# A change to a kernel

A Trainium2 kernel in Tile. Each change is traced through the code before it is run; then its result is given, and at the end why.

## The inputs

From the reference program:

~~~python
D_MODEL = 1024
BATCH = 1
SEQ = 128
DEPTH = 2
DEC_BATCH = 1
DEC_SEQ = 1024
PAST_LEN = 256
GRID_W = 64
N_MIXERS = 2
N_HYENA = (DEPTH + 1) // 2
N_MLA = DEPTH // 2
EPS = 1e-6
HY_WIDTH = D_MODEL
SHORT_CONV = 3
FILTER_BANDS = 16
FILTER_EMB = 1 + 2 * FILTER_BANDS
FILTER_HIDDEN = 64
FAST_DECAY_PCT = 0.3
SLOW_DECAY_PCT = 1.5
DECAY_TARGET = 1e-2
N_HEADS = 16
Q_LORA = 384
KV_LORA = 256
QK_NOPE = 64
QK_ROPE = 32
V_HEAD = 64
ROPE_THETA = 10000.0
Q_BLOCK = 128
MLA_IN = Q_LORA + KV_LORA + QK_ROPE + N_HEADS * V_HEAD
kernel_name = 'hybrid_hyena_mla_diffusion_step'
_drawn_inputs = setup_inputs
def setup_inputs(seed: int = 0) -> dict:
    key = jax.random.key(seed)
    ks = iter(jax.random.split(key, 40))
    f32 = jnp.float32
    def nrm(shape, s=1.0):
        return jax.random.normal(next(ks), shape, f32) * s
    D = D_MODEL
    return {
        'x_prompt': nrm((BATCH, SEQ, D)),
        'x_sample': nrm((DEC_BATCH, DEC_SEQ, D)),
        'cache_ckv': nrm((DEC_BATCH, N_MLA, PAST_LEN, KV_LORA)),
        'cache_kpe': nrm((DEC_BATCH, N_MLA, PAST_LEN, QK_ROPE)),
        'c': nrm((DEC_BATCH, D)),
        'c_ctx': nrm((D,)),
        'norm_w': 1.0 + nrm((DEPTH, D), 0.02),
        'ada_w': nrm((DEPTH, D, 3 * D), 0.5 * D ** -0.5),
        'ada_b': nrm((DEPTH, 3 * D), 0.02),
        'hy_w_in': nrm((N_HYENA, D, 4 * HY_WIDTH), D ** -0.5),
        'hy_conv_w': nrm((N_HYENA, SHORT_CONV, 3 * HY_WIDTH), 0.5),
        'hy_conv_b': nrm((N_HYENA, 3 * HY_WIDTH), 0.02),
        'hy_f_w1': nrm((N_HYENA, FILTER_EMB, FILTER_HIDDEN), FILTER_EMB ** -0.5),
        'hy_f_b1': nrm((N_HYENA, FILTER_HIDDEN), 0.02),
        'hy_f_freq': 1.0 + nrm((N_HYENA, FILTER_HIDDEN), 0.1),
        'hy_f_w2': nrm((N_HYENA, FILTER_HIDDEN, FILTER_HIDDEN), FILTER_HIDDEN ** -0.5),
        'hy_f_b2': nrm((N_HYENA, FILTER_HIDDEN), 0.02),
        'hy_f_w3': nrm((N_HYENA, FILTER_HIDDEN, 2 * HY_WIDTH), FILTER_HIDDEN ** -0.5),
        'hy_f_bias': nrm((N_HYENA, HY_WIDTH), 0.1),
        'hy_w_out': nrm((N_HYENA, HY_WIDTH, D), HY_WIDTH ** -0.5),
        'mla_w_in': nrm((N_MLA, D, MLA_IN), D ** -0.5),
        'mla_q_norm': 1.0 + nrm((N_MLA, Q_LORA), 0.02),
        'mla_w_qb': nrm((N_MLA, Q_LORA, N_HEADS * (QK_NOPE + QK_ROPE)), Q_LORA ** -0.5),
        'mla_kv_norm': 1.0 + nrm((N_MLA, KV_LORA), 0.02),
        'mla_w_kvb': nrm((N_MLA, KV_LORA, N_HEADS * (QK_NOPE + V_HEAD)), KV_LORA ** -0.5),
        'mla_w_o': nrm((N_MLA, N_HEADS * V_HEAD, D), (N_HEADS * V_HEAD) ** -0.5),
        'final_norm': 1.0 + nrm((D,), 0.02),
    }
def setup_inputs(seed=0):
    import zlib
    import numpy as np
    out = dict(_drawn_inputs(seed))
    spreads = {}
    factors = {'cache_ckv': 8.0,
     'cache_kpe': 8.0,
     'norm_w': 2.977,
     'hy_conv_b': 8.0,
     'hy_f_b1': 8.0,
     'hy_f_freq': 8.0,
     'hy_f_b2': 8.0,
     'hy_f_bias': 3.347,
     'mla_q_norm': 8.0,
     'mla_kv_norm': 7.321,
     'final_norm': 7.588}
    for name, (base, spread) in spreads.items():
        noise = np.random.default_rng([zlib.crc32(name.encode()), seed]).standard_normal(out[name].shape)
        drawn = base * np.exp(spread * noise) if base else spread * noise
        out[name] = __import__('jax').numpy.asarray(drawn.astype(out[name].dtype))
    for name, factor in factors.items():
        out[name] = (out[name] * factor).astype(out[name].dtype)
    return out
~~~

## The kernel

This version passes the check below. Parts that the changes do not touch are left out, as marked.

~~~python
import math
import numpy as np
import concourse.bacc as bacc
import concourse.bass as bass
import concourse.tile as tile
from concourse import mybir
from concourse.bass_utils import run_bass_kernel_spmd
F32 = mybir.dt.float32
F32R = mybir.dt.float32r
AF = mybir.ActivationFunctionType
ALU = mybir.AluOpType
AX = mybir.AxisListType
PSUM = bass.MemoryType.PSUM
DRAM = bass.MemoryType.DRAM
P = 128
D = 1024
# ... lines 17 to 26 left out
LAST = ()
# ... lines 28 to 31 left out
EV = lambda k, c: False
AK = 4, 2
K4B = 3
GB = 2
HP = ()
W_LO = "dve"
FK, FB, FN = 4, 1, 256
ORDER = """tm0 qm sm1 th0 tm1 sm0 tl0 fm qe sx1 th1 sm2 fx tm2 ql th2 a0 sx0 tm4 sx2 se2 sm3 se0 tl1 sm4 tl2 sx3 th4 se1 sm5 tm3 a1 th3 sx4 sx5 se5 tl4 se3
qm qe qm qm tl3 qe qe a2 r a4 ql a3 ql ql se4 ec et"""
AO = [int(s[1]) for s in ORDER.split() if s[0] == "a"]
# ... lines 42 to 48 stand in the diff
NT = 9
T = NT * P
EPS = 1e-6
NH = 16
QL, KVL, NOPE, ROPE, VH = 384, 256, 64, 32, 64
SCALE = 1.0 / math.sqrt(NOPE + ROPE)
RT = math.sqrt(0.5)
C1 = math.cos(math.pi / 8)
TN = math.tan(math.pi / 8)
TWO_PI = 2.0 * math.pi
# ... lines 59 to 63 left out
NK = 1408
C_COND, C_NORM, C_ADAB, C_CW, C_CB, C_QN, C_DC, C_FB = 0, 16, 32, 64, 136, 160, 163, 171
N_COLS = C_FB + 8
class K:
    def __init__(self, nc, tc, a):
        self.nc, self.tc, self.a = nc, tc, a
        self.V, self.S, self.G, self.PE = nc.vector, nc.scalar, nc.gpsimd, nc.tensor
    def pool(self, name, bufs=1, space=None, side=None):
        kw = {} if space is None else {"space": space}
        return self.tc.tile_pool(name=name, bufs=bufs, side=side, reuse_waits="tile", **kw)
    def hi(self, eng, out, src):
        if eng == "act":
            self.S.activation(out, src, AF.Copy)
        elif eng == "pool":
            self.G.tensor_scalar(out, src, 1.0, 0.0, ALU.mult, ALU.add)
        else:
            self.V.tensor_copy(out, src)
    def lo(self, eng, out, src, hi):
        e = self.V if eng == "dve" else self.G
        e.tensor_tensor(out, src, hi.bitcast(F32), ALU.subtract)
    def tt(self, out, x, y, op, eng=None):
        (eng or self.V).tensor_tensor(out, x, y, op)
    def stt(self, out, x, s, y, op1, op0=ALU.mult):
        self.V.scalar_tensor_tensor(out, x, s, y, op0, op1)
    def ada_chunk(self, layer, o, n, pool, ps, kk, bufs):
        pt = ps.tile([P, 512], F32, name="ada_ps", tag=self.ada_tag, bufs=self.nada)[:, 0:n]
# ... lines 90 to 101 left out
    def ada_turn(self, layer, m, o, n, ev, ps):
        pt = ps.tile([P, 512], F32, name="ada_ps", tag=self.ada_tag, bufs=self.nada)[:, 0:n]
# ... lines 104 to 107 left out
        bias = self.cols[:, c + b:c + e].unsqueeze(2).broadcast_to([P, e - b, 2])
# ... lines 109 to 115 left out
        pt = ps.tile([P, 512], F32, name="ada_ps", tag=self.ada_tag, bufs=self.nada)[:, 0:n]
        self.PE.matmul(pt[0:2, :], self.sel, ev, start=True, stop=True)
        row = pool.tile([2, n], F32, name="ada_row", tag="ada_row", bufs=1)
# ... lines 119 to 129 left out
        self.S.activation(junk, src, AF.Square, accum_out=ss)
        sd = pool.tile([P, 1], F32, name="sd_" + tag, tag="sd_" + tag)
        self.S.activation(sd, ss, AF.Sqrt, bias=self.eps, scale=1.0 / n)
# ... lines 133 to 135 left out
    def norm(self, xs, ys, pool, eng=None):
# ... lines 137 to 147 left out
        pt = ps.tile([P, 512], F32, name=tag, tag=tag, bufs=bufs)
# ... lines 149 to 194 left out
    def filters(self, pool, ps, hs):
# ... lines 196 to 214 left out
        top, low = slice(0, 64), slice(64, P)
# ... lines 216 to 221 left out
        pool, ps, hs = q["fpool"], q["ps"], q["hs"]
# ... lines 223 to 262 left out
        pt = ps.tile([P, 512], F32, name="sf_ps", tag="sf_ps", bufs=self.nsf)
# ... lines 264 to 267 left out
        tt, stt, A_, S_ = self.tt, self.stt, ALU.add, ALU.subtract
# ... lines 269 to 304 left out
    def dft_tile(self, k0, ab, q):
        pool, fh, fl = q["pool"], q["fch"], q["fcl"]
        hi = pool.tile([P, 3, 256], F32R, name="ab_hi")
        lo = pool.tile([P, 3, 256], F32R, name="ab_lo")
        self.hi("act", hi[:, 0:2], ab)
        self.lo("dve", lo[:, 0:2], ab, hi[:, 0:2])
        pt = q["ps"].tile([P, 2, 256], F32, name="df_ps", tag="df_ps", bufs=2)
# ... lines 312 to 392 left out
    def hyena_group(self, g, q):
        nc, pool, ps = self.nc, q["pool"], q["ps"]
# ... lines 395 to 398 left out
        q.update(E=E, O=O, SP=SP, T=Tt, g=g)
# ... lines 400 to 411 left out
        pt = ps.tile([P, 512], F32, name="sf_ps", tag="sf_ps", bufs=self.nsf)
        self.PE.transpose(pt[:, 0:P], v[:, 1025:1153], self.ident)
        self.S.copy(SP[:, 0:P], pt[:, 0:P])
        def emit(k0, ab):
            pt = self.dft_tile(k0, ab, q)
            pr = pool.tile([P, 2, P], F32, name="pr_o")
# ... lines 418 to 423 left out
        pt = ps.tile([P, 2, 256], F32, name="df_ps", tag="df_ps", bufs=2)
# ... lines 425 to 430 left out
        pp = pool.tile([P, 2, P], F32, name="pr_p", bufs=1)
        self.product(pt, True, q, pp)
        nc.sync.dma_start(q["PP"][g], pp)
    def gate_group(self, g, q, y=None):
        nc = self.nc
        x0 = self.conv_in(g, q)
        gt = q["early"].tile([P, 1153], F32, name="cv", bufs=3)
# ... lines 438 to 453 left out
    def load_const(self, pool, name, n, stage, tag="cst", step=256, queue=None, bufs=2):
# ... lines 455 to 459 left out
        hi = pool.tile([P, n], F32R, name=name + "_h", bufs=1)
        lo = pool.tile([P, n], F32R, name=name + "_l", bufs=1)
# ... lines 462 to 468 left out
    def inverse(self, g, q):
        nc, pool, ps = self.nc, q["pool"], q["ps"]
# ... lines 471 to 485 left out
        tt, stt = self.tt, self.stt
# ... lines 487 to 493 left out
        def two(t, i, j):
# ... lines 495 to 517 left out
        pt = ps.tile([P, 2, 256], F32, name="iv_ps", tag="iv_ps", bufs=3)
# ... lines 519 to 527 left out
        self.tt(y, y, xg, ALU.mult, self.G if g in YG else None)
    def load_w(self, src, pool, ncol, tag, bufs, raw_bufs=2, hi_eng="act", lo_eng="dve", lo_bufs=None, step=2, tag_raw="w_raw", size=None, stage=None):
        kt = src.shape[1]
        size = size or ncol
        h = pool.tile([P, kt, size], F32R, name=tag + "_h", tag=tag + "_h", bufs=bufs)[:, :, 0:ncol]
        l = pool.tile([P, kt, size], F32R, name=tag + "_l", tag=tag + "_l", bufs=lo_bufs or bufs)[:, :, 0:ncol]
        for k in range(0, kt, step):
            n = min(step, kt - k)
            raw = (stage or pool).tile([P, step, size], F32, name=tag_raw, tag=tag_raw, bufs=raw_bufs)[:, :, 0:ncol]
            self.nc.sync.dma_start(raw[:, :n], src[:, k:k + n, :])
            self.hi(hi_eng, h[:, k:k + n], raw[:, :n])
            self.lo(lo_eng, l[:, k:k + n], raw[:, :n], h[:, k:k + n])
        return h, l
# ... lines 541 to 544 left out
    def run(self):
        nc, tc, a = self.nc, self.tc, self.a
        with tc.tile_pool(name="small", bufs=1) as small, tc.tile_pool(name="dram", bufs=1, space=DRAM) as dr:
# ... lines 548 to 567 left out
    def hyena(self):
        nc, a, dr = self.nc, self.a, self.dr
# ... lines 570 to 574 left out
        hy = tc.alloc_tile_pool(name="hy", bufs=1, side="left", reuse_waits="tile")
        early = tc.alloc_tile_pool(name="early", bufs=1, side="left", reuse_waits="tile")
        ips = tc.alloc_tile_pool(name="ips", bufs=1, space=PSUM, reuse_waits="tile")
        self.hT, self.lT = hT, lT = [], []
        for c in range(3):
            hT.append(hy.tile([P, 8, 384], F32R, name=f"hT{c}"))
            lT.append(hy.tile([P, 8, 384], F32R, name=f"lT{c}"))
# ... lines 582 to 589 left out
        with self.pool("hsp", side="right") as hp:
            hs = hp.tile([P, T], F32R, name="hs")
            q.update(hs=hs)
            with self.pool("fp", 2, side="right") as fp, self.pool("ap", side="right") as ap, \
# ... lines 594 to 613 left out
                pts = [[ips.tile([P, 384], F32, name="ip_ps", tag="ip_ps", bufs=3) for _ in range(3)],
                       [ps.tile([P, 512], F32, name="sf_ps", tag="sf_ps", bufs=3)[:, 0:384] for _ in range(3)]]
                A = self.small.tile([P, 8, 2], F32, name="ada_A0")
                B = m0[:, 0:8, :]
# ... lines 618 to 669 left out
        with self.pool("pc", side="right") as pc, self.pool("pb1", 1, side="right") as pool, \
# ... lines 671 to 678 left out
            last = q["dft"][LAST] if LAST else q["last"]
# ... lines 680 to 712 left out
        lh = tc.alloc_tile_pool(name="lh", bufs=1, side="left", reuse_waits="tile")
        lhh, lhl = [], []
        for g in range(8):
            lhh.append(lh.tile([P, T], F32R, name=f"lhh{g}"))
            lhl.append(lh.tile([P, T], F32R, name=f"lhl{g}"))
# ... lines 718 to 721 left out
        A = self.small.tile([P, 8, 2], F32, name="ada_A1")
        self.ada_mod(1, m1, A, slice(0, 8))
        return lh, lhh, lhl, wp, wo, gd, (A, m1[:, 0:8, :])
    def w_out(self, px, wp, ps, lhh, lhl, wo, gd, A, B):
        nc, a = self.nc, self.a
        wo.append(self.load_w(a["w_out"][1], px, 512, "wo1", 1, raw_bufs=WRB, step=1))
        gb = self.load_gate(px, gd, "gb0")
        for tiles in WT:
            xs = [self.load_x(px, t, XB) for t in tiles]
            for h in range(2):
                o = slice(512 * h, 512 * h + 512)
                for x, t in zip(xs, tiles):
                    pt = ps.tile([P, 512], F32, name="wo_ps", tag="wo_ps", bufs=4)
                    self.mm3(pt, lhh, lhl, slice(P * t, P * t + P), *wo[h], 8)
                    tm = px.tile([P, 512], F32, name="wo_t", tag="wo_t", bufs=1)
                    self.tt(tm, pt, gb[:, 1 if t == 8 else 0, o], ALU.mult)
                    self.tt(x[:, o], x[:, o], tm, ALU.add, self.G)
            for x, t in zip(xs, tiles):
                nc.sync.dma_start(self.x1d[t], x)
            for i in range(0, len(tiles), 2):
                self.norm_mod(xs[i:i + 2], tiles[i:i + 2], px, ps, A, B, lhh, lhl)
    def split_t(self, ps, srcs, o, hT, lT, k, scale=None):
        n = len(srcs) * P
        pt = ps.tile([P, 512], F32, name="nm_ps", tag="nm_ps", bufs=3)
        for i, s in enumerate(srcs):
            self.PE.transpose(pt[:, P * i:P * i + P], s, self.ident)
        h, l = hT[:, k, o:o + n], lT[:, k, o:o + n]
        if scale is None:
            self.hi("act", h, pt[:, :n])
            self.lo("dve", l, pt[:, :n], h)
        else:
            self.S.activation(h, pt[:, :n], AF.Copy, scale=scale)
            self.V.scalar_tensor_tensor(l, pt[:, :n], scale, h.bitcast(F32), ALU.mult, ALU.subtract)
    def mla(self, lh, hT, lT, wp, wo, gd, AB):
        tc, dr = self.tc, self.dr
        GD = [dr.tile([P, T], F32, name=f"gate{k}") for k in range(8)]
        OG = [dr.tile([P, T], F32, name=f"og{k}") for k in range(8)]
        with self.pool("mcs", space=PSUM) as ps:
            with self.pool("wox", side="right") as px:
                self.w_out(px, wp, ps, hT, lT, wo, gd[0], *AB)
                self.mla_gate(0, px, ps, hT, lT, GD, 1)
# ... lines 763 to 789 stand in the diff
                    self.lo("dve", l, pt[:, :P * n], h)
                for h in range(1, 4):
                    self.mla_gate(h, wpool, ps, hT, lT, GD, 2)
                    if h == 1:
                        self.load_kq(m, "wk", 0, "act", "dve")
                        self.load_kq(m, "wq", 0, "act", "dve")
            lh.release()
            with self.pool("at") as at:
                self.attend(at, m)
                k4p.release()
                with self.pool("aw") as pool:
                    m["pool"] = pool
                    for last in self.attention(m):
                        if last:
                            wkq.release()
                            md.release()
                            e = self.out_load()
                    self.out_t(OG, e["pool"], ((0, 512),), *e["o"], "pool", "pool")
            self.mla_out(ps, OG, e, gd[1])
            e["pool"].release()
    def mla_in(self, pool, wpool, ps, hT, lT, m):
        nc, a = self.nc, self.a
        qnh, qnl, ckh, ckl, kp = m["qnh"], m["qnl"], m["ckh"], m["ckl"], m["kp"]
        qkv = pool.tile([P, NT, 672], F32, name="qkv", bufs=1)
        for h in range(2):
            wh, wl = self.load_w(a["wm_a"][h], wpool, 336, "wm", 2, raw_bufs=2, step=1, tag_raw="wm_raw")
            for t in range(NT):
                pt = ps.tile([P, 512], F32, name="wo_ps", tag="wo_ps", bufs=4)
                self.mm3(pt[:, :336], hT, lT, slice(P * t, P * t + P), wh, wl, 8)
                self.S.copy(qkv[:, t, 336 * h:336 * h + 336], pt[:, :336])
        kvr = pool.tile([P, KVL], F32, name="kvr", bufs=1)
        nc.sync.dma_start(kvr, a["kv_norm"].partition_broadcast(P))
        rt = pool.tile([P, 2, 8, ROPE], F32, name="rope_k", bufs=1)
        nc.sync.dma_start(rt, a["rope_k"])
        rq, ck = [], []
        for t in range(NT):
            r = self.rstd(pool, qkv[:, t, 0:QL], QL, "q")
            self.V.tensor_scalar(qkv[:, t, 0:QL], qkv[:, t, 0:QL], r, None, ALU.mult)
# ... lines 828 to 831 left out
        nc.sync.dma_start(a["s_kpe"], qkv[:, 8, QL + KVL:672])
        for g in range(3):
# ... lines 834 to 837 left out
            for k in range(2):
                self.split_t(ps, [qkv[:, t, QL + P * k:QL + P * k + P] for t in tiles],
                             512 * g if g < 2 else 1280, ckh, ckl, k)
        cc = pool.tile([P, 2, KVL], F32, name="c_ckv", bufs=1)
        nc.sync.dma_start(cc, a["c_ckv"].rearrange("(t p) c -> p t c", p=P))
        for k in range(2):
            self.split_t(ps, [cc[:, t, P * k:P * k + P] for t in range(2)], 1024, ckh, ckl, k)
        nc.sync.dma_start(kp[:, 8:10, :], a["c_kpe"].rearrange("(t p) c -> p t c", p=P))
        self.V.tensor_copy(kp[:, 10, :], qkv[:, 8, QL + KVL:672])
        x = qkv[:, 0:8, QL + KVL:672]
        t1 = pool.tile([P, 8, ROPE], F32, name="rk1", bufs=1)
        t2 = pool.tile([P, 8, ROPE], F32, name="rk2", bufs=1)
        self.tt(t1, x, rt[:, 0], ALU.mult)
        for o in (0, 16):
            for s in range(2):
                d, f = o + 8 * s, o + 8 * (1 - s)
                self.tt(t2[:, :, d:d + 8], x[:, :, f:f + 8], rt[:, 1, :, d:d + 8], ALU.mult)
        self.tt(kp[:, 0:8, :], t1, t2, ALU.add)
    def mla_gate(self, h, pool, ps, hT, lT, GD, bufs):
        wh, wl = self.load_w(self.a["wm_g"][h], pool, 256, "wm", bufs, raw_bufs=2, step=1, tag_raw="wm_raw",
                             size=336 if h else 256)
        for o in range(0, T, 384):
            for i in range(2):
                w = slice(P * i, P * i + P)
                pt = ps.tile([P, 512], F32, name="wo_ps", tag="wo_ps", bufs=4)[:, :384]
                for k in range(8):
                    for s, (a, b) in enumerate(((wh, hT), (wl, hT), (wh, lT))):
                        self.PE.matmul(pt, a[:, k, w], b[k][:, o:o + 384], start=s == 0 and k == 0, stop=s == 2 and k == 7)
                g = pool.tile([P, 384], F32, name="gsil", bufs=GB)
                self.S.activation(g, pt, AF.Silu)
                (self.nc.sync if h else self.nc.scalar).dma_start(GD[2 * h + i][:, o:o + 384], g)
    def attend(self, at, m):
# ... lines 870 to 887 stand in the diff
    def proj(self, m, w, kt, o, xh, xl, xo, n):
        pt = m["ps"].tile([P, 512], F32, name=PJ[0], tag=PJ[0], bufs=PJ[1])
        c = slice(xo, xo + n)
        wh, wl = w
        for s, (x, y) in enumerate(((wh, xh), (wl, xh), (wh, xl))):
# ... lines 893 to 917 stand in the diff
        pt = m["ps"].tile([P, 512], F32, name=VJ[0], tag=VJ[0], bufs=VJ[1])
        for s, (x, w) in enumerate(((ckh, wh), (ckh, wl), (ckl, wh))):
            for k in range(2):
                self.PE.matmul(pt[:, :256], x[:, k, P * t:P * t + P], w[:, k, 256:512], start=s == 0 and k == 0, stop=s == 2 and k == 1)
        yield
        pv = pt[:, :256].rearrange("p (j d) -> p j d", d=VH)
        self.hi("act", V[:, t, :, 0:VH], pv)
# ... lines 925 to 949 stand in the diff
        order = (0, 2, 1, 3)
        def start(n):
# ... lines 952 to 967 stand in the diff
                    pass
        m["fin"] = None
# ... lines 970 to 980 stand in the diff
            for G in range(4):
                for ci in range(4):
                    yield G == 3 and ci == 3
                    todo = [[], [], [], []]
                    nxt = None
                    if ci < 3 or G < 3:
                        nxt, work = start(4 * G + ci + 1)
                        for x, w in zip(QX[ci], work):
                            todo[x].append(w)
                    if ci == 3 and G < 3:
                        for x in (1, 3):
                            todo[x] += [self.k_proj(m, x // 2, b) for b in range(3)]
                    if ci == 2:
                        pp = self.prompt(m, nxt)
                    for x in PX[ci]:
# ... lines 996 to 1001 stand in the diff
                            self.load_kq(m, ("wk", "wq")[x // 3], G + 1, "pool", "pool")
                        u = nx
                    cur = nxt
                if G < 3:
                    now(self.v_proj(m, t) for t in range(11))
        self.finish(m, "fm")
        self.finish(m, "fx")
    def steps(self, m, u, nx):
        begun = [[], []]
        def begin():
            w = u["todo"].pop(0)
# ... lines 1013 to 1015 left out
            begun[0].append(w)
        def go_on(part):
            if begun[part]:
                w = begun[part].pop(0)
                next(w, None)
                if part == 0:
                    begun[1].append(w)
        for s in ORDER.split():
# ... lines 1024 to 1028 left out
            elif not u:
                pass
            elif what[0] != "q":
                self.step(m, u, what, n)
            elif what != "qm":
                go_on(int(what == "ql"))
            elif u["todo"]:
                begin()
        if nx:
            sm = nx["sm"]
            for b in (1, 2):
                self.tt(sm[:, :, 0], sm[:, :, 0], sm[:, :, b], ALU.add, self.G)
        while u and (u["todo"] or any(begun)):
# ... lines 1042 to 1044 left out
    def step(self, m, u, what, n):
        pool, ps, gt, j = m["pool"], m["ps"], u["gt"], u["j"]
        if what == "tm":
            pt = ps.tile([P, 512], F32, name="nm_ps", tag="nm_ps", bufs=3)
            for i in range(4):
                self.PE.transpose(pt[:, P * i:P * i + P], u["p"][i % 2][n // 2][:, P * (2 * (n % 2) + i // 2):P * (2 * (n % 2) + i // 2) + P], self.ident)
            u[n] = [pt] + [pool.tile([P, 512], F32R, name="pt_" + x, bufs=PTN) for x in "hl"]
        elif what == "th":
            self.hi("act", u[n][1], u[n][0])
        elif what == "tl":
            self.lo("dve", u[n][2], u[n][0], u[n][1])
        elif what == "a":
            first, final = AO[0], AO[-1]
            if n == first:
                u["po"] = ps.tile([P, 512], F32, name="av_ps", tag="av_ps", bufs=1)
            for s in range(2):
                for e in range(2):
                    self.PE.matmul(u["po"][:, :256], m["V"][:, 2 * n + e, j, :], u[n][1 + s][:, 256 * e:256 * e + 256],
                                   start=n == first and e + s == 0, stop=n == final and e + s == 2)
        elif what == "r":
            if not u["odd"]:
                m["rr"] = pool.tile([P, 2, P], F32, name="rr", bufs=2)
            r = u["sm"][:, :, 3:4]
            self.V.reciprocal(r, u["sm"][:, :, 0:1])
            self.G.tensor_copy(m["rr"][:, :, VH * u["odd"]:VH * u["odd"] + VH], r.broadcast_to([P, 2, VH]))
        elif what == "ec":
            if not u["odd"]:
                m["ot"], m["ov"] = (pool.tile([P, 256], F32, name=n, bufs=1) for n in ("ot", "ov"))
            self.half(m["ov"], u["po"][:, :256], u["odd"])
# ... lines 1074 to 1080 stand in the diff
        x, y = slice(64, 128), slice(0, 64)
        if not odd:
            x, y = y, x
        self.S.copy(ov[x], po[y])
    def halves(self, out, po, ov, odd):
        x = slice(64, 128) if odd else slice(0, 64)
        self.tt(out[x], po[x], ov[x], ALU.add)
    def finish(self, m, what):
        if not m["fin"]:
            return
        pt, ot, g, rr, out = m["fin"]
        if what == "fm":
            for i in range(2):
                self.PE.transpose(pt[:, P * i:P * i + P], rr[:, i], self.ident)
        else:
            ov = m["ov"]
            self.S.copy(ov, pt)
            self.tt(g, ov, g, ALU.mult, self.G)
            self.tt(g, ot, g, ALU.mult, self.G)
            self.nc.gpsimd.dma_start(out, g)
            m["fin"] = None
# ... lines 1102 to 1121 stand in the diff
        pt = ps.tile([P, 512], F32, name="nm_ps", tag="nm_ps", bufs=3)
        for j in range(4):
            self.PE.transpose(pt[:, P * j:P * j + P], p[:, P * j:P * j + P], self.ident)
        yield
        h, l = (pool.tile([P, 512], F32R, name="pt_" + x, bufs=PTN) for x in "hl")
# ... lines 1127 to 1133 stand in the diff
        yield
        po = ps.tile([P, 512], F32, name="nm_ps", tag="nm_ps", bufs=3)
        for j in range(4):
            for s, x in enumerate((h, l)):
# ... lines 1138 to 1144 stand in the diff
        yield
        for odd in range(2):
            self.halves(ot, heads(po)[:, 2 * odd:2 * odd + 2], ov, odd)
        yield
        for i in range(2):
            self.PE.transpose(po[:, P * i:P * i + P], rr[:, i], self.ident)
        yield
        yield
        self.tt(g, po[:, :256].rearrange("p (i c) -> p i c", c=P), g, ALU.mult)
        self.tt(g, ot, g, ALU.mult, self.G)
        for i in range(2):
            self.nc.sync.dma_start(m["OG"][2 * c["G"] + i][:, T - P:T], g[:, i])
    def score(self, m, c, what, i, b):
# ... lines 1158 to 1190 stand in the diff
                d += w
            self.hi(hi, oh[:, k, :n], x)
            self.lo(lo, ol[:, k, :n], x, oh[:, k, :n])
    def mla_out(self, ps, OG, e, gd):
        nc, a = self.nc, self.a
        with self.pool("ew", 2, side="left") as pool:
            with self.urgent():
                gb = self.load_gate(pool, gd, "gb1")
                ws = e["w"] + [self.load_w(a["w_o"][1], pool, 512, "wo1", 1, raw_bufs=2, step=1)]
            fin = pool.tile([P, D], F32, name="fin", bufs=1)
            nc.sync.dma_start(fin, a["fin_norm"].partition_broadcast(P))
            for tiles, parts in ((range(4), None), ((8, 4, 5), ((1024, P), (512, 256))), ((6, 7), ((768, 256),))):
                if parts:
                    oh, ol = (pool.tile([P, 8, 384], F32R, name=n) for n in ("oh", "ol"))
                    self.out_t(OG, pool, parts, oh, ol, "act", "dve")
# ... lines 1206 to 1209 left out
                for t in tiles:
                    x = pool.tile([P, D], F32, name="x_in", bufs=6)
                    nc.sync.dma_start(x, self.x1d[t])
                    xs.append((x, pool.tile([P, 2], F32, name="e_ss", bufs=6)))
                for h in range(2):
                    o = slice(512 * h, 512 * h + 512)
                    for i, t in enumerate(tiles):
                        x, ss = xs[i]
                        pt = ps.tile([P, 512], F32, name="wo_ps", tag="wo_ps", bufs=4)
                        self.mm3(pt, *o8, slice(P * i, P * i + P), *ws[h], 8)
                        tm = pool.tile([P, 512], F32, name="wo_t")
                        self.tt(tm, pt, gb[:, 1 if t == 8 else 0, o], ALU.mult)
                        self.tt(x[:, o], x[:, o], tm, ALU.add)
                        self.S.activation(tm, x[:, o], AF.Square, accum_out=ss[:, h:h + 1])
                for (x, ss), t in zip(xs, tiles):
                    self.tt(ss[:, 0:1], ss[:, 0:1], ss[:, 1:2], ALU.add)
                    self.S.activation(ss[:, 0:1], ss[:, 0:1], AF.Sqrt, bias=self.eps, scale=1.0 / D)
# ... lines 1227 to 1232 left out
def _constants():
# ... lines 1234 to 1240 left out
    low = m < 64
# ... lines 1242 to 1256 left out
    low = p < 64
# ... lines 1258 to 1260 left out
    i = np.where(low, -2 * np.sin(t0), -2 * np.sin(t8))
    i[0] = np.cos(np.pi * m[0])
    sg = np.where(low, 1, -1)
    r, i = np.concatenate([r, sg * r], 1), np.concatenate([i, sg * i], 1)
    ic = [r / n, i / n]
    for k0 in range(1, 8):
        t = ang(k0, m, p)
        ic.append(np.concatenate([-np.sin(t), np.cos(t), np.sin(t)], 1) * (2 / n))
    out["ic"] = np.concatenate(ic, 1).astype(f32)
# ... lines 1270 to 1273 left out
    out["ip"] = (np.concatenate([r, i], 1) / 256).astype(f32)
    z = []
    for L in (1024, 128):
# ... lines 1277 to 1279 left out
        z.append(np.concatenate([t, np.cos(bands * w), -np.sin(bands * w)], 1).T)
    out["zemb"] = np.ascontiguousarray(np.concatenate(z, 1)).astype(f32)
# ... lines 1282 to 1285 left out
    out["trow"] = np.concatenate([ts, tp])
    out["ident"] = np.eye(P, dtype=f32)
    sel = np.zeros((P, 2), f32)
    for g in range(4):
        for c in range(2):
            sel[32 * g + c, c] = 1
    out["sel"] = sel
    inv = f32(10000.0) ** (-np.arange(0, 16, 2, dtype=f32) / f32(16))
    tok = np.arange(1024)
    ar = (tok // 64).astype(f32)[:, None] * inv
    ac = (tok % 64).astype(f32)[:, None] * inv
    cs = np.concatenate([np.cos(ar), np.cos(ar), np.cos(ac), np.cos(ac)], 1).astype(f32)
# ... lines 1298 to 1308 stand in the diff
def _ktiles(w, cols):
    k, n = w.shape
    return np.ascontiguousarray(w.reshape(k // P, P, n // cols, cols).transpose(2, 1, 0, 3))
def _layout(i):
    k = _constants()
    out = {n: v for n, v in k.items() if n[0] != "_"}
    cond = np.stack([_columns(i["c"][0]), _columns(i["c_ctx"])], 2).reshape(P, 16)
    cw = i["hy_conv_w"][0].reshape(3, 24, P).transpose(2, 1, 0).reshape(P, 72)
    out["cols"] = np.ascontiguousarray(np.concatenate(
        [cond, _columns(i["norm_w"][0]), _columns(i["norm_w"][1]),
         _columns(i["ada_b"][0][:2048]), _columns(i["ada_b"][1][:2048]), cw, _columns(i["hy_conv_b"][0]),
         _columns(i["mla_q_norm"][0]), _columns(k["_decay"]), _columns(i["hy_f_bias"][0])], 1))
    out["xs"], out["xp"] = i["x_sample"][0], i["x_prompt"][0]
    out["ada_w"] = np.stack([_ktiles(i["ada_w"][l], 256) for l in range(2)])
    out["ada_gb"] = np.ascontiguousarray(i["ada_b"][:, 2048:])
    out["w_in"] = _ktiles(i["hy_w_in"][0], P)
    out["f_w1"], out["f_w2"], out["f_w3"] = i["hy_f_w1"][0], i["hy_f_w2"][0], i["hy_f_w3"][0]
    out["f_cols"] = np.ascontiguousarray(np.stack([i["hy_f_freq"][0], i["hy_f_b1"][0], i["hy_f_b2"][0]], 1))
    out["w_out"] = _ktiles(i["hy_w_out"][0], 512)
    wi = i["mla_w_in"][0]
    by_pair = [0, 2, 1, 3]
    wg = np.ascontiguousarray(wi[:, 672:].reshape(D, 4, 4, VH)[:, :, by_pair]).reshape(D, D)
# ... lines 1331 to 1337 stand in the diff
             wk[..., NOPE:].reshape(KVL, 4, 256)]
    out["w_kvb"] = _ktiles(np.concatenate(parts, 2).reshape(KVL, 2048), 512)
    out["w_o"] = _ktiles(np.ascontiguousarray(i["mla_w_o"][0].reshape(4, 4, VH, D)[:, by_pair]).reshape(D, D), 512)
    out["kv_norm"], out["fin_norm"] = i["mla_kv_norm"][0], i["final_norm"]
    out["c_ckv"], out["c_kpe"] = i["cache_ckv"][0, 0], i["cache_kpe"][0, 0]
    return {n: np.ascontiguousarray(v) for n, v in out.items()}
OUTS = {"y_p": (P, D), "y_s": (1024, D), "s_ckv": (P, KVL), "s_kpe": (P, ROPE)}
def kernel(**inputs):
    arrays = _layout({n: np.asarray(v) for n, v in inputs.items()})
# ... lines 1347 to 1353 left out
    return (r["y_p"].reshape(1, P, D), r["y_s"].reshape(1, 1024, D),
            r["s_ckv"].reshape(1, 1, P, KVL), r["s_kpe"].reshape(1, 1, P, ROPE))
~~~

## The check

Each version is built for the chip and then run in the instruction-level simulator with its race detector on. The run must end, and the outputs must be finite and agree with the reference within bounds. A version can fail by a data race, a semaphore race, a deadlock, NaN or inf, wrong values, a read of memory that it has not written, or a refusal by the build. The simulator fills memory that was never written with NaN and refuses most reads of bytes that still belong to an earlier tile. Tile gives a tile its slot at its first write; tiles of one tag take their slots in the order in which the code first writes them, while other ready work may be reordered; a deadlock over slots is found when the kernel is built. The race detector takes semaphore waits and drains, with what follows from them, as order. Queue order serves between TensorE's matmuls and transposes, except in the row-tile case below; on another engine it does not order a compute instruction's write after an earlier compute instruction's read, whatever the distance. It also counts as data races, when nothing orders them, two engines on one PSUM bank and 32-partition quadrant, reads included; two matmuls from different row tiles of one tiling mode into one bank and quadrant; and two Pool instructions in which different Q7 cores both read or both write the same 16 partitions, the cores being counted from each operand's start partition. A wait on an engine's compute instruction covers its earlier compute instructions. Most reads of SBUF or PSUM bytes last written under another tensor's name are refused, padding included.

## Change 1, to the kernel above

~~~diff
--- before.py
+++ after.py
@@ -42,7 +42,7 @@
 PB = 3, 3, 3
 PTN = 4
 MS = "PE", "DVE", "Activation"
-QX = (0, 1, 1), (0, 1, 1), (0, 1, 1), (0, 2, 2)
+QX = (0, 1, 1), (0, 1, 1), (0, 1, 1), (0, 0, 1)
 PX = (), (), (3,), (0, 0, 1)
 PJ = "wo_ps", 4
 VJ = "nm_ps", 3
@@ -763,27 +763,26 @@
             wp.release()
             md = tc.alloc_tile_pool(name="md", bufs=1, side="right", reuse_waits="tile")
             m = dict(qnh=md.tile([P, 3, T], F32R, name="qnh"), qnl=md.tile([P, 3, T], F32R, name="qnl"),
-                     ckh=md.tile([P, 2, NK], F32R, name="ckh"), ckl=md.tile([P, 2, NK], F32R, name="ckl"),
-                     kp=md.tile([P, 11, ROPE], F32, name="kp"), GD=GD, OG=OG, ps=ps)
+                     ckh=md.tile([P, 2, NK], F32R, name="ckh"), ckl=md.tile([P, 2, NK], F32R, name="ckl"), GD=GD, OG=OG, ps=ps)
             with self.pool("mww", side="left") as wpool:
+                m["kp"] = wpool.tile([P, 11, ROPE], F32, name="kp")
                 with self.pool("mw", side="left") as pw:
                     self.mla_in(pw, wpool, ps, hT, lT, m)
                 wkq = tc.alloc_tile_pool(name="wkq", bufs=1, side="right", reuse_waits="tile")
                 m["wpool"] = wkq
                 k4p = tc.alloc_tile_pool(name="k4p", bufs=1, side="right", reuse_waits="tile")
                 m["kr"] = [k4p.tile([P, NK], F32R, name="kr" + x) for x in "hl"]
-                k2 = k4p.tile([P, 11, 2, ROPE], F32, name="k2")
-                x, y = (v.rearrange("p t (a s i) -> p t a s i", a=2, s=2) for v in (m["kp"], k2[:, :, 1]))
-                self.G.tensor_copy(k2[:, :, 0], m["kp"])
-                self.G.tensor_copy(y[:, :, :, 0], x[:, :, :, 1])
-                self.G.tensor_scalar(y[:, :, :, 1], x[:, :, :, 0], -1.0, None, ALU.mult)
+                k2 = k4p.tile([P, 11, ROPE], F32, name="k2")
+                x = m["kp"].rearrange("p t (a s i) -> p t a s i", a=2, s=2)
+                y = k2.rearrange("p t (s a i) -> p t s a i", a=2, s=2)
+                for i in range(2):
+                    self.G.tensor_copy(y[:, :, i], x[:, :, :, i])
                 for c in range(0, 11, 4):
                     n = min(4, 11 - c)
                     pt = ps.tile([P, 512], F32, name="nm_ps", tag="nm_ps", bufs=3)
                     for i in range(n):
-                        k4 = k4p.tile([P, 2, 2 * ROPE], F32, name="k4", bufs=K4B)
-                        x = k2[:, c + i].rearrange("p e r -> p (e r)")
-                        self.V.tensor_copy(k4, x.unsqueeze(1).broadcast_to([P, 2, 2 * ROPE]))
+                        k4 = k4p.tile([P, 4, ROPE], F32, name="k4", bufs=K4B)
+                        self.V.tensor_copy(k4, k2[:, c + i].unsqueeze(1).broadcast_to([P, 4, ROPE]))
                         self.PE.transpose(pt[:, P * i:P * i + P], k4.rearrange("p j r -> p (j r)"), self.ident)
                     h, l = (x[:, P * c:P * c + P * n] for x in m["kr"])
                     self.hi("act", h, pt[:, :P * n])
@@ -870,18 +869,21 @@
         nc, a, ps = self.nc, self.a, m["ps"]
         kT = [at.tile([P, 4, NK], F32R, name=f"kT{i}") for i in range(2)]
         qT = [[at.tile([P, 4, 256 + P * b], F32R, name=f"qT{b}{i}") for i in range(2)] for b in range(2)]
+        rT = [[at.tile([P, 256 + P * b], F32R, name=f"rT{b}{i}") for i in range(2)] for b in range(2)]
         V = at.tile([P, 11, 4, P], F32R, name="Vt")
-        m.update(kT=kT, qT=qT, V=V)
-        for j in (0, 2, 1, 3):
-            r = slice(64 * (j // 2), 64 * (j // 2) + 64)
-            for i, (x, y) in enumerate(zip(kT, m["kr"])):
-                x, y = x[r, j, :], y[r, :].bitcast(F32)
-                if j:
-                    nc.gpsimd.dma_start(x.bitcast(F32), y)
-                elif i:
-                    self.S.copy(x, y)
-                else:
-                    self.V.tensor_copy(x, y)
+        m.update(kT=kT, qT=qT, rT=rT, V=V)
+        for j, i in ((0, 0), (0, 1), (2, 0), (2, 1), (1, 0), (3, 0), (1, 1), (3, 1)):
+            r = self.quad(j ^ i)
+            x, y = kT[1][r, j, :], m["kr"][i][r, :].bitcast(F32)
+            if j + i > 2 or j == 1:
+                nc.gpsimd.dma_start(x.bitcast(F32), y)
+            elif i:
+                self.S.copy(x, y)
+            else:
+                self.V.tensor_copy(x, y)
+    @staticmethod
+    def quad(j):
+        return slice(32 * j, 32 * j + 32)
     def load_kq(self, m, what, G, hi, lo):
         w, n = (self.a["w_kvb"], 512) if what == "wk" else (self.a["w_qb"], 384)
         m[what] = self.load_w(w[G], m["wpool"], n, what, 1, raw_bufs=1, hi_eng=hi, lo_eng=lo, step=1)
@@ -893,25 +895,22 @@
             for k in range(kt):
                 self.PE.matmul(pt[:, :n], x[:, k, o:o + P], y[:, k, c], start=s == 0 and k == 0, stop=s == 2 and k == kt - 1)
         return pt
-    def pair_out(self, pt, n, hi, lo, o, jh, scale=None):
-        rows = ((slice(0, 64), jh + 2), (slice(64, 128), jh))
-        for r, j in rows:
-            if scale is None:
-                self.hi("act", hi[r, j, o:o + n], pt[r, :n])
-            else:
-                self.S.activation(hi[r, j, o:o + n], pt[r, :n], AF.Copy, scale=scale)
-        yield
-        for r, j in rows:
-            h, l = hi[r, j, o:o + n], lo[r, j, o:o + n]
-            if scale is None:
-                self.lo("dve", l, pt[r, :n], h)
-            else:
-                self.stt(l, pt[r, :n], scale, h.bitcast(F32), ALU.subtract)
-    def k_proj(self, m, pr, b):
+    def k_proj(self, m, pr, b, first=False):
         o, n = 512 * b, 384 if b == 2 else 512
         pt = self.proj(m, m["wk"], 2, P * pr, m["ckh"], m["ckl"], o, n)
         yield
-        yield from self.pair_out(pt, n, *m["kT"], o, pr)
+        A, B = m["kT"]
+        rows = ((slice(0, 64), slice(64, P), pr + 2), (slice(64, P), slice(0, 64), pr))
+        for r, _, j in rows:
+            self.hi("act", A[r, j, o:o + n], pt[r, :n])
+        yield
+        for r, x, j in rows:
+            h = A[r, j, o:o + n]
+            self.lo("dve", A[x, j, o:o + n], pt[r, :n], h)
+            if first:
+                self.G.tensor_copy(B[r, j, o:o + n], h)
+            else:
+                self.nc.sync.dma_start(B[r, j, o:o + n].bitcast(F32), h.bitcast(F32))
     def v_proj(self, m, t):
         wh, wl = m["wk"]
         ckh, ckl, V = m["ckh"], m["ckl"], m["V"]
@@ -925,25 +924,52 @@
         yield
         self.lo("dve", V[:, t, :, VH:P], pv, V[:, t, :, 0:VH])
     def q_proj(self, m, c, part, first=False):
-        n, qh, ql = c["n"], c["qh"], c["ql"]
+        n, A, B = c["n"], c["qA"], c["qB"]
         pt = self.proj(m, m["wq"], 3, (256, 0, 128)[part], m["qnh"], m["qnl"], c["q0"], n)
         yield
+        top, low = slice(0, 64), slice(64, P)
         if part:
-            yield from self.pair_out(pt, n, qh, ql, 0, part - 1, SCALE)
+            rows = ((top, low, part + 1), (low, top, part - 1))
+            for r, _, j in rows:
+                self.S.activation(A[r, j, :n], pt[r, :n], AF.Copy, scale=SCALE)
+            yield
+            for r, x, j in rows:
+                h = A[r, j, :n]
+                if first and part == 1:
+                    self.S.activation(A[x, j, :n], pt[r, :n], AF.Copy, scale=SCALE)
+                else:
+                    self.nc.sync.dma_start(A[x, j, :n].bitcast(F32), h.bitcast(F32))
+                self.stt(B[r, j, :n], pt[r, :n], SCALE, h.bitcast(F32), ALU.subtract)
             return
-        for i in range(2):
-            x = m["pool"].tile([P, 384], F32, name=f"rot{i}", bufs=1)[:, :n]
-            self.S.copy(x, pt[:, :n])
-            for r in range(0, P, 64):
-                y = r + 32 * i, r + 32 - 32 * i
-                if first:
-                    self.V.tensor_copy(x[y[1]:y[1] + 32], pt[y[0]:y[0] + 32, :n])
-                else:
-                    self.nc.sync.dma_start(x[y[1]:y[1] + 32], x[y[0]:y[0] + 32])
-            self.tt(x, x, c["rq"][:, :n], ALU.mult, None if first else self.G)
-            for r, j in ((slice(0, 64), i), (slice(64, P), i + 2)):
-                self.hi("act" if first else "pool", qh[r, j, :n], x[r])
-                self.lo("dve" if first else "pool", ql[r, j, :n], x[r], qh[r, j, :n])
+        xt, yt = (m["pool"].tile([P, 384], F32R, name=f"rot{i}", bufs=1)[:, :n] for i in range(2))
+        x, y = xt.bitcast(F32), yt.bitcast(F32)
+        e = slice(0, 256)
+        self.S.copy(x[:, e], pt[:, e])
+        if n > 256:
+            self.S.activation(x[:, 256:], pt[:, 256:n], AF.Copy, scale=SCALE)
+        for r, o in ((top, low), (low, top)):
+            if first:
+                self.V.tensor_copy(y[o, e], pt[r, e])
+            else:
+                self.S.copy(y[o, e], pt[r, e])
+        eng = self.V if first else self.G
+        for i, z in enumerate((x, y)):
+            self.tt(z[:, e], z[:, e], c["rq"][:, i], ALU.mult, eng)
+        self.tt(x[:, e], x[:, e], y[:, e], ALU.add, eng)
+        self.hi("act" if first else "pool", yt, x)
+        self.lo("dve" if first else "pool", xt, x, yt)
+        rd = [self.dr.tile([4, 2, 16, n], F32, name=f"rope{c['G']}_{c['q0']}_{i}") for i in range(2)]
+        for d, z in zip(rd, (y, x)):
+            for i in range(2):
+                self.nc.sync.dma_start(d[:, i], z[64 * i:64 * i + 64])
+        h, l = (d.rearrange("j s x c -> (j s x) c") for d in rd)
+        for j in (0, 2, 1, 3):
+            for i in range(2):
+                self.nc.sync.dma_start(B[self.quad(j ^ i), j, :n].bitcast(F32), h[self.quad(j)])
+            if j == 0:
+                for t, o in ((0, 0), (1, 64)):
+                    for r in (0, 64):
+                        self.nc.sync.dma_start(c["rl"][t][(r + o) % P:(r + o) % P + 64, :n].bitcast(F32), l[r:r + 64])
         yield
     def attention(self, m):
         nc, pool = self.nc, m["pool"]
@@ -952,16 +978,16 @@
             G, c = divmod(n, 4)
             q0 = 256 * c
             n = 384 if c == 3 else 256
-            qh, ql = m["qT"][c % 2]
-            gt = pool.tile([P, 2, 256], F32, name="gt", bufs=2)
-            for i in range(2):
-                nc.sync.dma_start(gt[:, i], m["GD"][2 * G + i][:, q0:q0 + 256])
-            rq = pool.tile([P, 384], F32, name="rope_q", bufs=1)
-            nc.sync.dma_start(rq[:, :n], self.a["rope_q"][:, q0:q0 + n])
-            c = dict(G=G, q0=q0, n=n, qh=qh, ql=ql, gt=gt, rq=rq)
+            qA, qB = m["qT"][c % 2]
+            rq = pool.tile([P, 2, 256], F32, name="rope_q", bufs=1)
+            nc.sync.dma_start(rq, self.a["rope_q"][:, :, q0:q0 + 256])
+            c = dict(G=G, q0=q0, n=n, qA=qA, qB=qB, rl=m["rT"][c % 2], gt=[], rq=rq)
             return c, [self.q_proj(m, c, p, G + q0 == 0) for p in range(3)]
+        def gate(c, i):
+            c["gt"].append(pool.tile([P, 256], F32, name=f"gt{i}", bufs=1))
+            nc.sync.dma_start(c["gt"][i], m["GD"][2 * c["G"] + i][:, c["q0"]:c["q0"] + 256])
         def unit(c, x):
-            return dict(c, j=order[x], odd=x % 2, last=x == 3, todo=[], p=[], mx=[])
+            return dict(c, j=order[x], odd=x % 2, last=x == 3, todo=[], p=[[None] * 3 for _ in range(2)])
         def now(work):
             for g in work:
                 for _ in g:
@@ -970,11 +996,11 @@
         with self.urgent():
             cur, work = start(0)
             now(work[:1])
-        now(self.k_proj(m, 0, b) for b in range(3))
+        now(self.k_proj(m, 0, b, True) for b in range(3))
         now(work[1:])
+        now(self.k_proj(m, 1, b) for b in range(3))
         u = unit(cur, 0)
         self.steps(m, None, u)
-        now(self.k_proj(m, 1, b) for b in range(3))
         now(self.v_proj(m, t) for t in range(11))
         ordered = {getattr(mybir.EngineType, e) for e in MS}
         with self.tc.manual_schedule(engines=ordered):
@@ -996,6 +1022,8 @@
                         todo[x].insert(0, pp)
                     for x in range(4):
                         u["todo"] = todo[x]
+                        if x % 2 == 0:
+                            gate(cur, x // 2)
                         nx = unit(cur, x + 1) if x < 3 else unit(nxt, 0) if nxt else None
                         self.steps(m, u, nx)
                         if ci == 2 and G < 3 and x in (0, 3):
@@ -1074,7 +1102,7 @@
         elif what == "et":
             self.halves(m["ot"], u["po"][:, :256], m["ov"], u["odd"])
             if u["odd"]:
-                m["fin"] = [u["po"][:, 256:512], m["ot"], gt[:, j % 2], m["rr"], m["OG"][2 * u["G"] + j % 2][:, u["q0"]:u["q0"] + 256]]
+                m["fin"] = [u["po"][:, 256:512], m["ot"], gt[j % 2], m["rr"], m["OG"][2 * u["G"] + j % 2][:, u["q0"]:u["q0"] + 256]]
         elif what in ("fm", "fx"):
             self.finish(m, what)
     def half(self, ov, po, odd):
@@ -1102,20 +1130,24 @@
     def prompt(self, m, c):
         pool, ps, kT = m["pool"], m["ps"], m["kT"]
         heads = lambda x: x.rearrange("p (j c) -> p j c", j=4)
-        qh, ql = (x[:, :, 256:384] for x in (c["qh"], c["ql"]))
+        qA, qB = (x[:, :, 256:384] for x in (c["qA"], c["qB"]))
         g = pool.tile([P, 2, P], F32, name="gp", bufs=1)
         for i in range(2):
             self.nc.sync.dma_start(g[:, i], m["GD"][2 * c["G"] + i][:, T - P:T])
-        pt = ps.tile([P, 512], F32, name="wo_ps", tag="wo_ps", bufs=4)
+        pts = [ps.tile([P, 512], F32, name="wo_ps", tag="wo_ps", bufs=4) for _ in range(2)]
+        k = slice(NK - P, NK)
         for j in range(4):
-            for s, (x, y) in enumerate(((qh, kT[0]), (qh, kT[1]), (ql, kT[0]))):
-                self.PE.matmul(pt[:, P * j:P * j + P], x[:, j, :], y[:, j, NK - P:NK], start=s == 0, stop=s == 2)
+            po, r = pts[j % 2][:, P * (j // 2):P * (j // 2) + P], self.quad(j % 2)
+            for s, (x, y) in enumerate(((qA, kT[0]), (qB, kT[1]))):
+                self.PE.matmul(po, x[:, j, :], y[:, j, k], start=s == 0, stop=False)
+            self.PE.matmul(po, c["rl"][j // 2][r, 256:384], kT[1][r, j % 2, k], start=False, stop=True, tile_position=(32 * (j % 2), 0))
         yield
         mx, sm = (pool.tile([P, 4], F32, name=n + "p", bufs=1) for n in ("mx", "sm"))
-        p = pool.tile([P, 512], F32, name="pp", tag="pp")
-        self.V.tensor_reduce(mx, heads(pt), AX.X, ALU.max, negate=True)
+        p = pool.tile([P, 512], F32, name="pp", tag="pp", bufs=1)
+        for i in range(2):
+            self.V.tensor_reduce(mx[:, i::2], pts[i][:, :256].rearrange("p (j c) -> p j c", j=2), AX.X, ALU.max, negate=True)
         for j in range(4):
-            self.S.activation(p[:, P * j:P * j + P], pt[:, P * j:P * j + P], AF.Exp, bias=mx[:, j:j + 1],
+            self.S.activation(p[:, P * j:P * j + P], pts[j % 2][:, P * (j // 2):P * (j // 2) + P], AF.Exp, bias=mx[:, j:j + 1],
                               accum_out=sm[:, j:j + 1])
         yield
         yield
@@ -1127,7 +1159,7 @@
         self.hi("act", h, pt)
         yield
         self.lo("dve", l, pt, h)
-        rr = pool.tile([P, 2, P], F32, name="rrp", bufs=1)
+        rr = pool.tile([P, 2, P], F32, name="rr", bufs=2)
         self.V.reciprocal(sm, sm)
         for i in range(2):
             self.G.tensor_copy(rr[:, i].rearrange("p (e d) -> p e d", d=VH), sm[:, i::2].unsqueeze(2).broadcast_to([P, 2, VH]))
@@ -1138,7 +1170,7 @@
                 self.PE.matmul(po[:, P * j:P * j + P], m["V"][:, NK // P - 1, j, :], x[:, P * j:P * j + P],
                                start=s == 0, stop=s == 1)
         yield
-        x = pool.tile([P, 512], F32, name="pp", tag="pp")
+        x = pool.tile([P, 512], F32, name="pp", tag="pp", bufs=1)
         ot, ov = (x[:, o:o + 256].rearrange("p (i c) -> p i c", c=P) for o in (0, 256))
         for odd in range(2):
             self.half(ov, heads(po)[:, 2 * odd:2 * odd + 2], odd)
@@ -1158,33 +1190,44 @@
         pool, j = m["pool"], c["j"]
         o, n = 512 * b, 256 if b == 2 else 512
         if what == "sm":
-            if len(c["p"]) == i:
-                c["p"].append([pool.tile([P, 256 if x == 2 else 512], F32, name=f"prob{x}", bufs=PB[x]) for x in range(3)])
-                c["mx"].append(pool.tile([P, 4], F32, name="mx", bufs=3))
-                if i == 0:
-                    c["sm"] = pool.tile([P, 2, 4], F32, name="sm", bufs=3)
-            pt = c["s", i, b] = m["ps"].tile([P, 512], F32, name="wo_ps", tag="wo_ps", bufs=4)
-            for s, (x, y) in enumerate(((c["qh"], m["kT"][0]), (c["qh"], m["kT"][1]), (c["ql"], m["kT"][0]))):
-                self.PE.matmul(pt[:, :n], x[:, j, P * i:P * i + P], y[:, j, o:o + n], start=s == 0, stop=s == 2)
+            if "sm" not in c:
+                c["sm"] = pool.tile([P, 2, 4], F32, name="sm", bufs=3)
+            pt = m["ps"].tile([P, 512], F32, name="wo_ps", tag="wo_ps", bufs=4)
+            if ("mx", i) not in c:
+                c["mx", i] = pool.tile([P, 4], F32, name="mx", bufs=3)
+            c["s", i, b] = pt[:, :n]
+            t = slice(P * i, P * i + P)
+            for s, (x, y) in enumerate(((c["qA"], m["kT"][0]), (c["qB"], m["kT"][1]))):
+                self.PE.matmul(pt[:, :n], x[:, j, t], y[:, j, o:o + n], start=s == 0, stop=False)
+            two = (2,) if b == 2 else (0, 1)
+            if all(("s", i, x) in c for x in two):
+                for e, b in enumerate(two):
+                    k = (j + 2 * e) % 4
+                    r, o = self.quad(k), 512 * b
+                    self.PE.matmul(c["s", i, b], c["rl"][e][r, t], m["kT"][1][r, k, o:o + n], start=False, stop=True,
+                                   tile_position=(32 * k, 0))
         elif what == "sx":
-            mx = c["mx"][i]
-            self.V.tensor_reduce(mx[:, b:b + 1], c["s", i, b][:, :n], AX.X, ALU.max)
+            mx = c["mx", i]
+            self.V.tensor_reduce(mx[:, b:b + 1], c["s", i, b], AX.X, ALU.max)
             if b == 2:
                 self.V.tensor_reduce(mx[:, 3:4], mx[:, 0:3], AX.X, ALU.max, negate=True)
         elif what == "se":
-            self.S.activation(c["p"][i][b], c["s", i, b][:, :n], AF.Exp, bias=c["mx"][i][:, 3:4],
-                              accum_out=c["sm"][:, i, b:b + 1])
+            c["p"][i][b] = pool.tile([P, n], F32, name=f"prob{b}", bufs=PB[b])
+            self.S.activation(c["p"][i][b], c["s", i, b], AF.Exp, bias=c["mx", i][:, 3:4], accum_out=c["sm"][:, i, b:b + 1])
     def out_load(self):
         tc = self.tc
         eo = tc.alloc_tile_pool(name="eo", bufs=1, side="right", reuse_waits="tile")
         e = dict(pool=eo)
-        e["w"] = [self.load_w(self.a["w_o"][0], eo, 512, "wo0", 1, raw_bufs=1, step=1, hi_eng="pool", lo_eng="pool")]
+        e["w"] = [self.load_w(self.a["w_o"][0], eo, 512, "wo0", 1, raw_bufs=2, step=1, hi_eng="pool", lo_eng="pool")]
         e["o"] = [eo.tile([P, 8, 512], F32R, name=f"o{i}") for i in range(2)]
         return e
     def out_t(self, OG, pool, parts, oh, ol, hi, lo):
         n = sum(w for _, w in parts)
         for k in range(8):
-            x = pool.tile([P, 512 if n == 512 else 384], F32, name="og_in", tag="og_in", bufs=2 if n == 512 else 3)[:, :n]
+            if n == 512:
+                x = pool.tile([P, 512], F32, name="og_in", tag="w_raw", bufs=2)
+            else:
+                x = pool.tile([P, 384], F32, name="og_in", bufs=3)[:, :n]
             d = 0
             for o, w in parts:
                 self.nc.sync.dma_start(x[:, d:d + w], OG[k][:, o:o + w])
@@ -1298,11 +1341,10 @@
     sn = np.concatenate([-np.sin(ar), np.sin(ar), -np.sin(ac), np.sin(ac)], 1).astype(f32)
     lay = lambda x: np.ascontiguousarray(x.reshape(8, P, 32).transpose(1, 0, 2))
     out["rope_k"] = np.stack([lay(cs), lay(sn)], 1)
-    one = np.ones((P, 32), f32)
-    cs = np.concatenate([cs, one])
     sn = np.concatenate([np.sin(x) for x in (ar, ar, ac, ac)], 1).astype(f32)
-    sn = np.concatenate([sn, 0 * one])
-    out["rope_q"] = np.tile(np.concatenate([cs, sn], 1).T, (2, 1)) * f32(SCALE)
+    sn = sn.reshape(-1, 2, 2, 8) * np.array([-1, 1], f32)[:, None]
+    lay = lambda x: np.repeat(x.transpose(2, 1, 3, 0).reshape(2, 1, 16, -1), 4, 1).reshape(P, -1)
+    out["rope_q"] = np.stack([lay(cs.reshape(-1, 2, 2, 8)), lay(sn)], 1) * f32(SCALE)
     return out
 def _columns(x):
     return x.reshape(-1, P).T
@@ -1331,7 +1373,7 @@
     out["wm_a"], out["wm_g"] = _ktiles(wi[:, :672], 336), _ktiles(wg, 256)
     wq = i["mla_w_qb"][0].reshape(QL, 4, 4, NOPE + ROPE)
     parts = [wq[:, :, [2, 0], :NOPE].reshape(QL, 4, P), wq[:, :, [3, 1], :NOPE].reshape(QL, 4, P),
-             wq[..., NOPE:].reshape(QL, 4, P)]
+             wq[..., NOPE:].reshape(QL, 4, 4, 2, 2, 8).transpose(0, 1, 4, 2, 3, 5).reshape(QL, 4, P)]
     out["w_qb"] = _ktiles(np.concatenate(parts, 2).reshape(QL, 1536), 384)
     wk = i["mla_w_kvb"][0].reshape(KVL, 4, 4, NOPE + VH)
     parts = [wk[:, :, [2, 0], :NOPE].reshape(KVL, 4, P), wk[:, :, [3, 1], :NOPE].reshape(KVL, 4, P),
~~~

### Trace

1. The hunks in order.
- `QX[3]` becomes (0, 0, 1): the next group's `q_proj` parts start in earlier units.
- `kp` moves to `wpool`; `k2` becomes [P,11,32] in (s a i) order; `k4` holds four copies.
- `attend`: new `rT` tiles; `kT[1]` gets rope-key hi/lo quadrants by `quad(j ^ i)`.
- `k_proj`: `A` holds hi and lo on opposite halves; `B` gets hi by Pool copy or DMA.
- `q_proj`: `qA` holds hi twice, `qB` lo; rope on `rot0/rot1`, through DRAM tiles `rd` into `B` and `rl`.
- `start`/`gate`: `rope_q` [P,2,256]; `gt0/gt1` with bufs=1; second `k_proj` moves earlier.
- `prompt`, `score`: two full matmuls plus one 32-row matmul with `tile_position`; `pp` bufs=1, `rr` tag shared.
- `out_load`/`out_t`: `raw_bufs=2`, tag `w_raw`.
- Constants `rope_q` and `w_qb` re-laid.

2. Do the nope halves line up? `w_kvb` and `w_qb` order heads [2,0], [3,1]. `k_proj` rows: top to j=pr+2, low to j=pr. `q_proj` part 1: top to j=2, low to j=0; part 2: top to j=3, low to j=1. So heads 0, 1 use r=64..127 and heads 2, 3 use r=0..63 on both sides. `qA`·`kT[0]`: half r is qh·kh, half x is qh·kl. `qB[r]`·`kT[1][r]` is ql·kh. Three terms, as before.

3. Do the rope quadrants avoid the nope half? j=0: quad(0), quad(1) = 0..63; j=1: quad(1), quad(0); j=2: quad(2), quad(3) = 64..127; j=3: quad(3), quad(2). Each is the half opposite r. `kT[1][quad(j), j]` is kr hi (i=0) and `[quad(j^1), j]` is kr lo. `B[quad(j^i), j]` gets `h[quad(j)]` twice, giving qh·kh + qh·kl. All 128 rows of every j are written.

4. Rope order. `w_qb` axes (QL,4,j,a,s,i) transposed by (0,1,4,2,3,5) give partitions (s,j,a,i). `d[:, i] <- z[64i:64i+64]` places s=i, 4×16 rows; `(j s x)` yields per head (s,a,i), equal to `y` of `k2`. `rope_q`: `cs` (tok,a,s,i) transposed to (s,a,i,tok), repeated over j. Sign: s=0 gets −sin. `y[o] = pt[r]` swaps s. So out[s=0] = x0·cos − x1·sin and out[s=1] = x1·cos + x0·sin, the same as `t2` in `mla_in` with `[-sin, sin]`. Columns 256..383 get `scale=SCALE` only; the old table had cos 1, sin 0 times SCALE there. For ci=3, q0=768, n=384 ends at 1152 = T.

5. The third term. `rl[0]` = l; `rl[1]` rows (r+64)%128 = l[r], so quad k holds head (k+2)%4. In `score`, e=0: k=j, `rl[0][quad j]` with `kT[1][quad j, j]`, hi. e=1: k=(j+2)%4, `rl[1][quad k]` is head j, `kT[1][quad k, k]` is hi rope key, shared by all heads. In `prompt`, j=2 takes `rl[1][quad 0]` (head 2) with `kT[1][quad 0, 0]`; j=3 takes `rl[1][quad 1]` (head 3). The values agree; both operands start at partition 32k, matching the tile position.

6. Order of score steps. By the printed `o, n` and `se2 sm3`, n maps to (i,b) with three blocks per i; the mapping lines 1024–1028 are left out. ORDER has `sm1 … sm0 … sx1 … sm2 … sx0 … sx2`, then `sm3 … sm4 … sx3 … sm5 … sx4 sx5`. Both `stop=True` matmuls of b=0,1 issue at `sm0` (`sm4`), before any `sx`. Each has its own bank, so a `start=True` clears no other group's bits.

7. Row-tile rule in `score`. The pair e=0, e=1 uses row tiles j and j+2, but into `c["s",i,0]` and `c["s",i,1]`, two live `wo_ps` tiles, so different banks. Within one bank the earlier matmuls are 128-row mode and the last is 32-row mode: one matmul per bank of that mode. On slot reuse, a 32-row write from another k hits a bank after `sx`/`se` read it; the new tile's first matmul waits for those reads, which waited for the old `stop` matmul. That chain gives the order.

8. Row-tile rule in `prompt`. `pts[0]` takes j=0, 2, both at `32*(j%2)` = 0; `pts[1]` takes j=1, 3, both at 32. One row tile per bank. In `pts[0]`, j=2's `start=True` clears bits after j=0's group has ended; the Trainium skill page "PSUM — Partial Sum Buffer" states that only bits are cleared and that matmuls complete in program order, so columns 0..127 survive. `mx[:, i::2]` receives heads i, i+2, matching the Exp indexing.

9. Are the cross-partition ops legal? `lo("dve", A[x], pt[r], h)`: one SBUF input, `h`, starting where the PSUM input starts; only the output moves by 64, as `half` does on ScalarE and the old `tensor_copy` did on VectorE by 32. The Trainium skill page "VectorE: DVE Perf Modes" limits the start partitions of SBUF inputs only. `self.G.tensor_copy(B[r], h)` keeps partitions, but its cores count from the operand start: rows 0..63 and 64..127 are disjoint, and b=0..2 repeat the same starts, so among these copies no 16 partitions are served by two cores. Later Pool ops on `rot` start at 0. DMAs carry `bitcast(F32)` on their SBUF sides, and the DRAM tiles `rd` are F32, so none casts.

10. `rot` aliasing. `hi(yt, x)` overwrites `y` after the add read it; `lo(xt, x, yt)` is in place. `y[:, 256:]` is first written by `hi` over all n columns, and `x[:, 256:]` by the scaled copy. The DMAs read only written columns. `rT[0]` is 256 wide, `rT[1]` 384, chosen by `c % 2`; ci=3 uses the wide one.

11. Timing of the next group. At ci=3, x=0 and x=1 run the next group's projections into `qT[0]`, last read in ci=2, with `wq` reloaded at ci=2, x=3. Part 0 at ci=2, x=0 for c=3 has read the old `wq` in program order before. `prompt` is inserted at ci=2, x=3, after c=3's parts 0..2 at x=0, 1, 1. `k_proj` at x=1 (pr 0: heads 0, 2) and x=3 (pr 1) follow the old placing; new is that e=1 reads `kT[1][quad k, k]` of another head, but only rope rows, written once in `attend` and never by `k_proj`.

12. Slots. `gt0` is read by `fx` of unit x=2 for the pair finished at x=1. `gate(cur, 1)` at x=2 writes `gt1`, whose last reader is `fx` at x=0. `gate(cur, 0)` at x=0 writes `gt0`, last read at the previous x=2. Neither waits on later work. `fx` sends `g` by GpSimd DMA, the reload waits on it. `wo_ps` with 4 slots: `prompt` takes two at the first `qm`, before `sm1`; with `sm1`, `sm0` that fills four. `sm2` needs a fifth, freed by the Exps at `qe`, which precedes `sm2` in ORDER. The second `qm` group lies after `se3`. `rr` bufs=2: the prompt's `rr` lives across PX[3] units (0,0,1) beside one attention `rr`; the earlier `rr` is freed at `fm` of x=0. Exact placement of the prompt stages depends on left-out lines 1013–1015 and 1042–1044. `pp` bufs=1: `p` is freed by its transposes before `x` is written.

13. Space. `rT` adds 5 KiB; `gt`, `pp`, `rrp`, `kp` shrink. In the last `out_t`, `pool` is "aw", so tag `w_raw` there is 2×2 KiB as before; `eo` grows 2 KiB. The total cannot be formed.

14. Forecast. No fault is certain. The riskiest new access is the pair of 32-row matmuls in `score`, closed by their separate `wo_ps` tiles, and in `prompt` by `pts[j % 2]` with `32 * (j % 2)`. Possible faults remain: a slot cycle on `wo_ps` or `rr`, a space refusal, a tile-position refusal at 96. A pass is expected.

Verdict before the run: it passes the check (chance of passing: 66 in 100).

### Result

The version passed the check. It also gave the right result on a Trainium2 chip.

## Why change 1 passed

A near version failed with a data race:

~~~text
PsumBankConflict: PSUM bank conflict (core 0): PE WRITE(wo_ps_11938) and the earlier PE WRITE(wo_ps_11938) both use PSUM bank 2, partitions 0-31, and nothing orders them: the earlier instruction is PE instruction #6053 and engine PE is only synchronized with PE instructions through #6030. PSUM collision: two Tensor Engine matmuls from different row tiles (stationary operands at SBUF partitions 0 and 32, tiling mode 32x128) write the same PSUM bank quadrant (partitions 0-127 and 0-127) without ordering. The PE array runs different row tiles of one tiling mode concurrently; on trn2 this is NRT error 1004 (PSUM_COLLISION) at 4 or more fp32 columns per matmul and silently wrong sums at 1-2 colum [cut]
~~~

From that version to this one:

~~~diff
--- before.py
+++ after.py
@@ -1135,16 +1135,18 @@
         for i in range(2):
             self.nc.sync.dma_start(g[:, i], m["GD"][2 * c["G"] + i][:, T - P:T])
-        pt = ps.tile([P, 512], F32, name="wo_ps", tag="wo_ps", bufs=4)
+        pts = [ps.tile([P, 512], F32, name="wo_ps", tag="wo_ps", bufs=4) for _ in range(2)]
+        k = slice(NK - P, NK)
         for j in range(4):
-            po, r = pt[:, P * j:P * j + P], self.quad(j)
+            po, r = pts[j % 2][:, P * (j // 2):P * (j // 2) + P], self.quad(j % 2)
             for s, (x, y) in enumerate(((qA, kT[0]), (qB, kT[1]))):
-                self.PE.matmul(po, x[:, j, :], y[:, j, NK - P:NK], start=s == 0, stop=False)
-            self.PE.matmul(po, c["rl"][0][r, 256:384], kT[1][r, j, NK - P:NK], start=False, stop=True, tile_position=(32 * j, 0))
+                self.PE.matmul(po, x[:, j, :], y[:, j, k], start=s == 0, stop=False)
+            self.PE.matmul(po, c["rl"][j // 2][r, 256:384], kT[1][r, j % 2, k], start=False, stop=True, tile_position=(32 * (j % 2), 0))
         yield
         mx, sm = (pool.tile([P, 4], F32, name=n + "p", bufs=1) for n in ("mx", "sm"))
         p = pool.tile([P, 512], F32, name="pp", tag="pp", bufs=1)
-        self.V.tensor_reduce(mx, heads(pt), AX.X, ALU.max, negate=True)
+        for i in range(2):
+            self.V.tensor_reduce(mx[:, i::2], pts[i][:, :256].rearrange("p (j c) -> p j c", j=2), AX.X, ALU.max, negate=True)
         for j in range(4):
-            self.S.activation(p[:, P * j:P * j + P], pt[:, P * j:P * j + P], AF.Exp, bias=mx[:, j:j + 1],
+            self.S.activation(p[:, P * j:P * j + P], pts[j % 2][:, P * (j // 2):P * (j // 2) + P], AF.Exp, bias=mx[:, j:j + 1],
                               accum_out=sm[:, j:j + 1])
         yield
~~~

The exposed place is the new 32-row rope matmul with `tile_position` in `prompt`. The near version wrote all four heads into one tile `pt`, with `tile_position=(32 * j, 0)`, so row tiles 0, 32, 64 and 96 wrote one bank. The message names that: two PE writes to `wo_ps_11938`, bank 2, stationary operands at partitions 0 and 32, mode 32x128. These are j=0 and j=1, whose `self.quad(j)` starts at partitions 0 and 32. The rule comes from the message and from the Trainium skill page "PSUM — Partial Sum Buffer": different row tiles of one tiling mode may not write one bank and quadrant unordered, and queue order does not cover them.

This version allocates `pts = [ps.tile(...) for _ in range(2)]` and writes `pts[j % 2]` with `tile_position=(32 * (j % 2), 0)`. Heads 0 and 2 use row tile 0 in one bank, and heads 1 and 3 use row tile 32 in the other. The operands follow: `c["rl"][j // 2][r, ...]` picks `rl[1]`, whose quadrants 0 and 1 hold heads 2 and 3, and `kT[1][r, j % 2, k]` is the hi rope key shared by all heads.

`score` also pairs row tiles, `k = (j + 2 * e) % 4`, but into `c["s", i, 0]` and `c["s", i, 1]`, two live `wo_ps` tiles and so two banks.

The trace in hindsight. Step 8 decided it: "One row tile per bank", with step 7 for `score`. Step 12's "a fifth, freed by the Exps at `qe`" assumes `qe` runs the Exps. In `steps`, `qe` advances a generator from `begun[0]`, but its binding to the prompt's stages rests on left-out lines, as the step admits, so this is a guess, not shown false. Step 13 is false in its count of space. The 512-column `out_t` is called with `e["pool"]`, which is `eo`, not "aw". Its tag `w_raw` shares the two slots of `load_w`'s raw tiles and replaces the two `og_in` slots, so `eo` shrinks by 2 KiB instead of growing. `pp` does not shrink, since "aw" already has `bufs=1`, and `kp` only moves to `wpool`. Step 6 rested on the left-out mapping of n to (i,b); steps 12 and 13 left slots and space open. The pass settles those doubts: no slot cycle on `wo_ps` or `rr`, no space refusal, and tile position 96 in `score` was accepted.

To carry over. When a change adds matmuls with `tile_position` on 32-row slices, list for each PSUM tile which row tiles write it: different row tiles of one mode that write one bank and quadrant need separate PSUM tiles, a wait or an explicit drain, even at disjoint columns.
